# A change to a kernel

A Trainium2 kernel in raw Bass. Each change is traced through the code before it is run; then its result is given, and at the end why.

## The inputs

From the reference program:

~~~python
D_MODEL = 1024
BATCH = 1
SEQ = 256
DEPTH = 2
DEC_BATCH = 8
DEC_SEQ = 8
PAST_LEN = 1024
PAGE_SIZE = 128
N_A = DEPTH // 2
N_B = DEPTH - N_A
HEAD_DIM = 64
H_A = D_MODEL // HEAD_DIM
H_B = D_MODEL // HEAD_DIM
D_FF = ((8 * D_MODEL // 3 + 255) // 256) * 256
LORA_W = 64
LORA_A = 64
LORA_V = 32
LORA_G = 128
ATTN_BLOCK = 128
RMS_EPS = 1e-6
LNX_EPS = 64e-5
kernel_name = 'rwkv7_fox_yoco_macaron_step'
~~~

The reference program's inputs, by name, type and shape:

~~~text
x_prompt: float32 [1, 256, 1024]
x_sample: float32 [8, 8, 1024]
cache_k: float32 [80, 128, 16, 64]
cache_v: float32 [80, 128, 16, 64]
cache_logf: float32 [80, 128, 16]
state_wkv: float32 [1, 8, 16, 64, 64]
state_shift: float32 [1, 8, 1024]
page_table: int32 [8, 8]
ffn_norm: float32 [2, 2, 1024]
ffn_w_in: float32 [2, 2, 1024, 5632]
ffn_w_out: float32 [2, 2, 2816, 1024]
mix_norm: float32 [2, 1024]
rw_mu: float32 [1, 6, 1024]
rw_w_rkv: float32 [1, 3, 1024, 1024]
rw_w0: float32 [1, 1024]
rw_w1: float32 [1, 1024, 64]
rw_w2: float32 [1, 64, 1024]
rw_a0: float32 [1, 1024]
rw_a1: float32 [1, 1024, 64]
rw_a2: float32 [1, 64, 1024]
rw_v0: float32 [0, 1024]
rw_v1: float32 [0, 1024, 32]
rw_v2: float32 [0, 32, 1024]
rw_g1: float32 [1, 1024, 128]
rw_g2: float32 [1, 128, 1024]
rw_k_k: float32 [1, 1024]
rw_k_a: float32 [1, 1024]
rw_r_k: float32 [1, 16, 64]
rw_lnx_w: float32 [1, 1024]
rw_lnx_b: float32 [1, 1024]
rw_w_o: float32 [1, 1024, 1024]
kv_norm: float32 [1024]
w_kv: float32 [1024, 2048]
k_norm: float32 [64]
w_f: float32 [1024, 16]
b_f: float32 [16]
fox_w_q: float32 [1, 1024, 1024]
fox_q_norm: float32 [1, 64]
fox_w_o: float32 [1, 1024, 1024]
~~~

## The kernel

This version passes the check below. Parts that the changes do not touch are left out, as marked.

~~~python
from contextlib import ExitStack
import numpy as np
import concourse.bass as bass
from concourse import mybir
P = 128
D = 1024
DT = D // P
TP, BS, TS = 256, 8, 64
T = TP + TS
QS = TS // BS
H, HD = 16, 64
HP = H // 2
FF = 2816
FT = FF // P
PAST, PAGE = 1024, 128
PAGES = PAST // PAGE
C = 64
# ... lines 18 to 29 left out
PARAMS = ["ffn_norm", "mix_norm", "rw_mu", "rw_w0", "rw_a0", "rw_k_k", "rw_k_a", "rw_r_k",
          "rw_lnx_w", "rw_lnx_b", "kv_norm"]
PARAM_ROWS = {"ffn_norm": 4, "mix_norm": 2, "rw_mu": 6}
def plan_tiles():
    first, owner = {}, []
    def add(name, n, who="d"):
        first[name] = len(owner)
        owner.extend(who * n if len(who) == 1 else who)
    def ffn(n):
        if n != 2:
            add(f"norm_ffn{n}", 1, "a")
# ... lines 41 to 50 stand in the diff
    add("wa2", 2 * DT, "a")
    for q in range(1, 4):
        add(f"k.{q}", 2)
    add("shift_out", 2)
    add("r.0", 2, "a")
# ... lines 56 to 141 left out
def plan_slabs():
# ... lines 143 to 150 left out
    def ffn(n, slot):
        first_slab[f"up{n}"] = len(slabs)
        for j in range(FT + 12):
            slabs.append(((slot + j) % SLOTS, DT if j < FT or (j - FT) % 3 < 2 else FT - 2 * DT,
                          take((slot + j) % SLOTS)))
            if j == FT - 1:
                first_slab[f"down{n}"] = len(slabs)
# ... lines 158 to 173 left out
def const_arrays():
# ... lines 175 to 206 left out
    part, hd = i % C // H, i % H
# ... lines 208 to 215 left out
    at, out = {}, []
    n = 0
    for name, a in m.items():
        at[name] = (n, n + a.shape[1])
# ... lines 220 to 222 left out
def build(nc, A, O):
    first, owner = plan_tiles()
    def tl(name, m):
        return first[name] + m if name in first else first[f"{name}.{m // 2}"] + m % 2
    at, const_np = const_arrays()
    N_CONST = const_np.shape[1]
    freed = {"d": [0], "a": [0]}
# ... lines 230 to 232 left out
    row_of, rows = {}, 0
    for name in PARAMS:
        row_of[name] = rows
# ... lines 236 to 239 left out
    norms = ["ffn0", "mix0", "ffn1", "kv", "mix1", "ffn3"]
    split_norms = ["ffn0", "ffn1", "kv", "ffn2", "mix1", "ffn3"]
    with ExitStack() as ctx:
        def sb(name, shape, dt=F32):
            return ctx.enter_context(nc.sbuf_tensor(name, shape, dt))
        sems = {}
        def S(name):
            if name not in sems:
                sems[name] = ctx.enter_context(nc.semaphore(name))
            return sems[name]
        TW = DT * T
        h_f = sb("h", [P, TW])
        with nc.sbuf_tensor("xn", [P, TW], F32) as xn_f, nc.sbuf_tensor("ring", [P, 3, 2 * SLAB], F32) as ring, \
                nc.sbuf_tensor("arena", [P, 11 * TW], F32) as arena, nc.sbuf_tensor("extra", [P, 2048], F32) as extra:
            pass
        xn_r, ring_r, arena_r = sb("xn_r", [P, TW], F32R), sb("ring_r", [P, 3, 2 * SLAB], F32R), \
# ... lines 256 to 262 stand in the diff
        pt_sb = sb("pt_sb", [1, BS * PAGES], I32)
        ps = ctx.enter_context(nc.psum_tensor("ps", [P, 8, 512], F32))
        def feat(x):
            return x.rearrange("p (m t) -> p m t", m=DT)
        h, xn = feat(h_f[:, :]), feat(xn_f[:, :])
        def chunk(x, c):
            return x[:, :, c * C:(c + 1) * C]
        def A_(n):
            return feat(arena[:, n * TW:(n + 1) * TW])
        def AR_(n):
            return feat(arena_r[:, n * TW:(n + 1) * TW])
        def K(name):
            return const[:, at[name][0]:at[name][1]]
        def prm(name, m, row=0):
            r = row_of[name] + row * DT + m
            return par[:, r // P, r % P:r % P + 1]
        ident, ones, pair = K("ident"), K("ones"), K("pair")
# ... lines 280 to 284 left out
        eps, eps_ln, b_f = sm(1), sm(1), sm(1)
        omka = sm(DT)
        w_f = sm(DT * H).rearrange("p (k n) -> p k n", k=DT)
        shT = sm(DT * BS).rearrange("p (m b) -> p m b", m=DT)
# ... lines 289 to 303 left out
        xn_hi, xn_lo = feat(arena_r[:, o_xh:o_xh + TW]), feat(xn_r[:, :])
        x_hi = {n: xn_hi for n in split_norms}
        x_lo = {n: xn_lo for n in split_norms}
# ... lines 307 to 311 left out
        dve_freed = S("dve_freed_bank")
        act_freed = S("act_freed_bank")
        def bank(t, n=512, rows_=P):
            return ps[0:rows_, t % 8, 0:n]
# ... lines 316 to 325 left out
        def part(s, hi):
            slot, k, _ = slabs[s]
            return slot_(slot, True)[:, hi * SLAB:hi * SLAB + k * 256].rearrange("p (k m) -> p k m", k=k)
# ... lines 329 to 382 left out
        fstat = sb("fstat", [P, 2, 10])
# ... lines 384 to 386 left out
        def k_page(b, j):
            n = (b * PAGES + j) % K_BUFFERS
            return ring[:, n // 4, n % 4 * D:n % 4 * D + D]
# ... lines 390 to 393 left out
        k_feat = [arena[:, o7 + j * 2048:o7 + (j + 1) * 2048].rearrange("p (m t) -> p m t", m=HP) for j in range(2)]
        p_row = arena[:, o7 + 4096:o7 + 5184]
        p_T = arena[:, o7 + 5184:o7 + 6336].rearrange("p (g c) -> p g c", g=9)
        nfk_rep = arena[:, o7 + 6336:o7 + 7360]
        mask_new = arena[:, o7 + 7360:o7 + 7872].rearrange("p (b k) -> p b k", b=BS)
        o_two = arena[:, o7 + 7872:o7 + 8000]
        o_own = arena[:, o7 + 8000:o7 + 8256].rearrange("p (g d) -> p g d", g=4)
        s_new, sst = extra[:, 0:64], extra[:, 320:336]
        q_cur = [extra[:, 64:320], extra[:, 336:592]]
        nfk = extra[:, 640:1664].rearrange("p (b j h) -> p b j h", b=BS, j=PAGES)
        lfp = nfk
        FT_, LF = extra[0:H, 0:T], extra[0:H, T:2 * T]
# ... lines 406 to 418 stand in the diff
            turn_list += [(b, 1), (b, 2)] + ([(b - 1, PAGES)] if b else []) + [(b, j) for j in range(3, PAGES)]
            turn_list += [(b + 1, 0)] if b + 1 < BS else [(b, PAGES)]
        turn_at = {turned: n for n, turned in enumerate(turn_list)}
        def turn_bank(b, j, half):
            return PAGE_BANKS[(2 * turn_at[b, j] + half) % 4]
# ... lines 424 to 428 left out
        def _(sp):
            free_at = [None] * SLOTS
            def load(slot, pieces, frees):
                if free_at[slot]:
                    sp.wait_ge(*free_at[slot])
                for dst, src in pieces:
                    sp.dma_start(dst, src).then_inc(S(f"slab{slot}"), 16)
                free_at[slot] = frees
            def free_after(s, sem, value):
                free_at[slabs[s][0]] = (sem, value)
            def load_slab(s, src):
                load(slabs[s][0], [(raw(s), src)], None)
            def load_dense(name):
                for q in range(4):
# ... lines 443 to 452 stand in the diff
                        sp.wait_ge(tile_done, i * 8 + (base - 8 + 2 * j + 2))
                        src = w[:, bass.ds(i * 512 + (j // 2 * 256 + j % 2 * FF), 256)]
                        slot = slabs[s0 + j][0]
                        sp.dma_start(slab(slot, DT), src.rearrange("(k p) m -> p k m", p=P)
                                     ).then_inc(S(f"slab{slot}"), 16)
                for j in range(4):
                    free_after(s0 + j, tile_done, base + 32 + 2 * j + 2)
                for j in range(2):
                    load_slab(s0 + 20 + j, cols(w, 0, DT, 2560 + j * FF, 256))
                    free_after(s0 + 20 + j, tile_done, base + 40 + 2 * j + 2)
                for mp in range(4):
                    for s3 in range(3):
                        s = first_slab[f"down{n}"] + 3 * mp + s3
                        k0, k1 = 8 * s3, min(8 * s3 + 8, FT)
                        load_slab(s, cols(w_out[n], k0, k1, 256 * mp, 256))
                        if s3 < 2:
                            free_after(s, S("down_slab_used"), 8 * n + 2 * mp + s3 + 1)
# ... lines 470 to 502 stand in the diff
                 (tile_done, first["wa2"] + 2 * DT))
            sp.dma_start(g1, A["rw_g1"][0].rearrange("(k p) m -> p k m", p=P)).then_inc(S("gate_in"), 16)
            sp.dma_start(g2, A["rw_g2"][0]).then_inc(S("gate_in"), 16)
            for name in "krv":
                load_dense(name)
            load_slab(first_slab["wo"], cols(dense["wo"], 0, DT, 0, 256))
            def store_states(p):
                sp.wait_ge(act_freed, freed["a"][first[f"SS{p}"] + 2])
                sp.dma_start(O["wkv_sample"][0, :, 2 * p:2 * p + 2, :, :].rearrange("b e i j -> (e i) b j"),
                             state_out[p % 3].rearrange("p (b j) -> p b j", b=BS)).then_inc(S(f"state_out{p % 3}"), 16)
            free_at[0] = (dve_freed, freed["d"][first[f"Y{CHUNKS - 1}"] + 2])
# ... lines 514 to 533 left out
            sp.wait_ge(S("pt_in"), 16)
# ... lines 535 to 537 left out
            def load_k(b, j):
                G = b * PAGES + j
                if G >= K_BUFFERS:
                    sp.wait_ge(S("page_turned"), G - K_BUFFERS + 1)
                sp.dma_start(k_page(b, j), A["cache_k"][bass.ds(page_of(b, j), 1)].rearrange("a t h d -> (a t) (h d)")
                             ).then_inc(k_page_in(b, j)[0], 16)
            def load_v(b, j):
                if b:
                    sp.wait_ge(S("v_page_free"), (b - 1) * PAGES + j + 1)
                sp.dma_start(v_page(j), A["cache_v"][bass.ds(page_of(b, j), 1)].rearrange("a t h d -> (a t) (h d)")
                             ).then_inc(S(f"v_page{j}"), 16)
            sp.wait_ge(tile_done, first["down2"] + DT)
            for j in range(PAGES - 1):
                load_v(0, j)
            for q in range(3):
                sp.wait_ge(tile_done, first["q"] + 2 * q + 2)
                for j in range(4 * q, 4 * q + 4):
                    load_k(j // PAGES, j % PAGES)
            sp.wait_ge(S("page_space"), 1)
# ... lines 557 to 580 left out
        def _(pe):
            def begin(t):
                if t >= 8:
                    who = owner[t - 8]
                    pe.wait_ge({"d": dve_freed, "a": act_freed}[who], freed[who][t - 7])
            def end(mm):
                mm.then_inc(tile_done, 1)
            def split(s):
                pe.wait_ge(S("w_lo"), s + 1)
# ... lines 590 to 594 left out
            def dve_done(t):
                pe.wait_ge(dve_freed, freed["d"][t + 1])
            def act_done(t):
                pe.wait_ge(act_freed, freed["a"][t + 1])
            def norm(name):
                t = first["norm_" + name]
                begin(t)
                pe.wait_ge(S("squares"), norms.index(name) + 1)
                end(pe.matmul(bank(t, T), ones, root[:, :], start=True, stop=True))
            def gemm(name, x_hi, x_lo, ready=None, norm_name=None, parts=range(4)):
                for q in parts:
# ... lines 606 to 610 left out
                    for k, mt in order:
                        if k == 0:
                            begin(t + mt)
                        if ready and q == mt == 0:
                            if norm_name and k == DT - 1:
                                norm(norm_name)
                            pe.wait_ge(ready[0], ready[1] + k + 1)
                        mm = mm3(bank(t + mt, T), s, k, mt, x_hi[:, k, :], x_lo[:, k, :], k == 0, k == DT - 1)
                        if k == DT - 1:
# ... lines 620 to 625 stand in the diff
                d0 = freed["d"][base]
                xr = xn_ready(name)
                def up(j, k, mt):
                    mm = mm3(ps[:, (base + 2 * j + mt) % 8, 0:T], s0 + j % 4, k, mt, x_hi[name][:, k, :],
                             x_lo[name][:, k, :], k == 0, k == DT - 1)
# ... lines 631 to 636 stand in the diff
                    for k, mt in order:
                        if k == 0:
                            begin(base + 2 * j + mt)
                        if j == mt == 0:
                            if k == DT - 1 and n != 2:
                                norm(name)
                            pe.wait_ge(xr[0], xr[1] + k + 1)
                        up(j, k, mt)
                with pe.Fori(1, 5) as i:
                    for j in range(4):
                        pe.wait_ge(S("w_lo"), i * 4 + (s0 + j + 1))
                        order = [(k, mt) for k in range(DT) for mt in range(2)] if j == 0 else [
                            (k, mt) for mt in range(2) for k in range(DT)]
                        for k, mt in order:
                            if k == 0:
                                pe.wait_ge(dve_freed, i * 8 + (d0 + 2 * j + mt - 7))
# ... lines 653 to 660 left out
                for mp in range(4):
                    for s3 in range(3):
# ... lines 663 to 665 left out
                        for mt in range(2):
                            t = down + 2 * mp + mt
                            if s3 == 0:
                                begin(t)
                            for k in range(k0, k1):
                                if mp == mt == 0:
                                    pe.wait_ge(S("hid_split"), FT * n + k + 1)
                                mm = mm3(bank(t, T), s, k - k0, mt, hid_hi[:, k, :], hid_lo[:, k, :],
                                         k == 0, k == FT - 1)
                            if s3 == 2:
# ... lines 676 to 711 stand in the diff
            pe.wait_ge(S("rms_col"), 1)
            for g in range(2):
                pe.matmul(ps[:, t % 8, g * P:(g + 1) * P], rms_col[:, g:g + 1].to_broadcast([P, P]), ident,
                          start=True, stop=True)
            end(pe.matmul(ps[:, t % 8, 2 * P:T], rms_col[HD:P, 2:3].to_broadcast([HD, P]), ident[HD:P, HD:P],
                          start=True, stop=True))
            t = first["wa1"]
            begin(t)
# ... lines 720 to 747 left out
            def head_sums(name, src, ready):
                for m in range(DT):
                    t = first[name] + m
                    begin(t)
                    pe.wait_ge(ready, m + 1)
                    end(pe.matmul(bank(t, T), pair, src[:, m, :], start=True, stop=True))
            def head_totals(name, src, ready):
                t = first[name]
                begin(t)
                for m in range(DT):
                    pe.wait_ge(ready, m + 1)
                    g, c0 = m % 4 * 32, 2 - m // 4 * 2
# ... lines 760 to 818 left out
            def grams(name, src, c):
                def body(p, b_, q):
                    at = p * T + c * C
# ... lines 822 to 842 left out
            def variance(c):
# ... lines 844 to 846 left out
                for m in range(DT):
                    g, c0 = m % 4 * 32, 2 - m // 4 * 2
# ... lines 849 to 859 left out
            def inverse(c):
                lvs = levels(c)
                DT = DT_[c % 2]
                for n_lv, lv in enumerate(lvs):
                    prev = f"D{c}" if lv == lvs[0] else f"DD{c}_{lvs[n_lv - 1]}"
                    join = join_[join_count[c, lv] % 2]
# ... lines 866 to 986 left out
            pe.wait_ge(S("wf_in"), 32)
# ... lines 988 to 1048 left out
            def turn_probabilities(b):
# ... lines 1050 to 1057 left out
                pe.transpose(ps[0:TS, OUT, TURNED], p_row[:, PAST:PAST + TS], ident).then_inc(S("p_turned"), 1)
# ... lines 1059 to 1102 left out
            def unit_scores(b, u):
# ... lines 1104 to 1110 left out
                bk, c0 = SCORES + u // 2, u % 2 * 256
# ... lines 1112 to 1139 left out
            def turn_output(b):
                pe.wait_ge(S("o_own"), b * 2 + 2)
                pe.transpose(ps[:, OUT, TURNED], o_two, ident).then_inc(S("o_turned"), 1)
# ... lines 1143 to 1190 left out
        def _(act):
            def filled(t):
                act.wait_ge(tile_done, t + 1)
            def hi(s):
                slot, k, value = slabs[s]
                act.wait_ge(S(f"slab{slot}"), value)
                act.activation(part(s, 1), raw(s), ACT.Copy).then_inc(S("w_hi"), 1)
            def square(norm_name, m):
                i = norms.index(norm_name) * DT
                if m < 2:
                    act.wait_ge(S("squares"), norms.index(norm_name))
# ... lines 1202 to 1204 left out
            def high(name, m):
                act.activation(x_hi[name][:, m, :], h[:, m, :], ACT.Copy, scale=prm(*gain[name][:1], m, gain[name][1])
                               ).then_inc(S("xn_hi"), 1)
            def next_input(name, src, m):
                act.wait_ge(dve_freed, freed["d"][first[src] + m + 1])
# ... lines 1210 to 1212 left out
            def root_mean(name):
                t = first["norm_" + name]
                filled(t)
                act.activation(root[:, :], bank(t, T), ACT.Sqrt, bias=eps, scale=1.0 / D).then_inc(act_freed, 1)
# ... lines 1217 to 1222 left out
            def ffn(n):
                base, s0 = first[f"up{n}"], first_slab[f"up{n}"]
                d0 = freed["d"][base]
                def ups(i):
                    for j in range(4):
                        slot, _, value = slabs[s0 + j + 2]
                        act.wait_ge(S(f"slab{slot}"), i * 16 + value)
                        act.activation(part(s0 + j + 2, 1), raw(s0 + j + 2), ACT.Copy).then_inc(S("w_hi"), 1)
                        if i is peeled and j == 0 and n != 2:
                            root_mean(f"ffn{n}")
                        for mt in range(2):
                            if j % 2 == 0:
                                act.wait_ge(dve_freed, i * 8 + (d0 + 2 * j + mt + 1))
                                act.activation(sg[:, j + mt, :], sg[:, j + mt, :], ACT.Silu
                                               ).then_inc(S("silu_ready"), 1)
                            else:
                                act.wait_ge(dve_freed, i * 8 + (d0 + 2 * j + mt + 1))
                                f = 2 * (j // 2) + mt
                                act.activation(hid_hi[:, bass.ds(i * 4 + f, 1), :], hid[:, bass.ds(i * 4 + f, 1), :],
                                               ACT.Copy).then_inc(S("hid_hi"), 1)
                peeled = 0
                ups(peeled)
                with act.Fori(1, 5) as i:
                    ups(i)
                for j in range(2):
                    hi(s0 + 22 + j)
                    for mt in range(2):
                        if j == 0:
                            act.wait_ge(dve_freed, d0 + 40 + mt + 1)
                            act.activation(sg[:, mt, :], sg[:, mt, :], ACT.Silu).then_inc(S("silu_ready"), 1)
                        else:
                            act.wait_ge(dve_freed, d0 + 42 + mt + 1)
                            act.activation(hid_hi[:, 20 + mt, :], hid[:, 20 + mt, :], ACT.Copy
                                           ).then_inc(S("hid_hi"), 1)
                for mp in range(4):
                    for s3 in range(3):
                        s = first_slab[f"down{n}"] + 3 * mp + s3 + 2
                        if s < len(slabs) and (n, mp, s3) != (0, 3, 2):
                            hi(s)
                    if n < 3:
                        for m in (2 * mp, 2 * mp + 1):
                            next_input(("mix0", "kv", "mix1")[n], f"down{n}", m)
# ... lines 1265 to 1274 stand in the diff
            ffn(0)
            t = first["norm_mix0"]
            filled(t)
            act.activation(rms_col, bank(t, 3), ACT.Sqrt, bias=eps, scale=1.0 / D).then_inc(act_freed, 1)
            hi(first_slab["k"] + 1)
            def high_inputs(name):
                for m in range(DT):
                    act.wait_ge(S("xs_raw"), mixes.index(name) * DT + m + 1)
# ... lines 1283 to 1285 left out
            act.activation(root[0:HD, :], bank(first["wa1"], T, HD), ACT.Tanh)
            act.activation(root[HD:P, :], ps[HD:P, first["wa1"] % 8, 0:T], ACT.Copy).then_inc(act_freed, 1)
            hi(first_slab["k"] + 2)
            for m in range(DT):
                for e, (out, bias) in enumerate(((A_(6), "rw_w0"), (A_(7), "rw_a0"))):
# ... lines 1291 to 1296 left out
            for m in range(DT):
                act.wait_ge(dve_freed, freed["d"][tl("k", m) + 1])
# ... lines 1299 to 1306 left out
            act.wait_ge(dve_freed, freed["d"][first["kk_norm"] + 1])
            act.activation(root[:, :], rs[:, :], ACT.Sqrt).then_inc(S("kk_root"), 1)
# ... lines 1309 to 1328 left out
            act.activation(root[:, :], bank(first["g1"], T), ACT.Sigmoid).then_inc(act_freed, 1)
# ... lines 1330 to 1406 left out
            def head_roots(name, src_name, src, dst, sq_sem, norm_name, ahead=4, out=None):
                for q in range(4):
# ... lines 1409 to 1412 left out
                    for m in (2 * q, 2 * q + 1):
                        act.wait_ge(dve_freed, freed["d"][first[src_name] + m + 1])
                        act.activation(dst[:, m, :], src[:, m, :], ACT.Square).then_inc(S(sq_sem), 1)
                filled(first[name])
                act.activation(sg[:, 0, :] if out is None else out, bank(first[name], T), ACT.Sqrt, bias=eps,
                               scale=1.0 / HD).then_inc(act_freed, 1)
# ... lines 1419 to 1444 left out
            def fox_columns(hd):
                act.wait_ge(S("fox_turned"), hd + 1)
                act.activation(pT[:, hd % 2, :], ps[:, FOX, 0:3 * P], ACT.Copy).then_inc(S("fox_pT"), 1)
# ... lines 1448 to 1454 left out
            def out_high(m):
                act.wait_ge(S("fox_out"), m + 1)
                act.activation(oT_hi[:, m, 0:TP], oT[:, m, 0:TP], ACT.Copy).then_inc(S("o_hi"), 1)
            def past_forget(b, half):
# ... lines 1459 to 1462 left out
                elif not half:
                    act.wait_ge(dve_freed, freed["d"][first["q"] + DT])
# ... lines 1465 to 1510 left out
            act.activation(oT_hi[:, :, TP:T], oT[:, :, TP:T], ACT.Copy).then_inc(S("o_hi"), 1)
# ... lines 1512 to 1514 left out
        def _(dve):
# ... lines 1516 to 1520 left out
            def filled(t):
                dve.wait_ge(tile_done, t + 1)
            def free(ins, n=1):
                ins.then_inc(dve_freed, n)
            TT, TS_, STT, CP = dve.tensor_tensor, dve.tensor_scalar, dve.scalar_tensor_tensor, dve.tensor_copy
            def low(out, x, high):
                return TT(out, x, high.bitcast(F32), ALU.subtract)
            def lo(s):
                dve.wait_ge(S("w_hi"), s + 1)
                low(part(s, 0), raw(s), part(s, 1)).then_inc(S("w_lo"), 1)
# ... lines 1531 to 1534 left out
            def low_input(name, m):
                dve.wait_ge(S("xn_hi"), split_norms.index(name) * DT + m + 1)
                STT(x_lo[name][:, m, :], h[:, m, :], prm(gain[name][0], m, gain[name][1]),
                    x_hi[name][:, m, :].bitcast(F32), ALU.mult, ALU.subtract).then_inc(S("xn_split"), 1)
            def add_square(name, m):
                i = norms.index(name)
                dve.wait_ge(S("sq_ready"), i * DT + m + 1)
                if m == 0:
                    ins = CP(root[:, :], sg[:, 0, :])
                else:
                    dve.wait_ge(S("sq_added"), i * DT + m)
                    ins = TT(root[:, :], root[:, :], sg[:, m % 2, :], ALU.add)
                ins.then_inc(S("sq_added"), 1)
                if m == DT - 1:
                    dve.wait_ge(S("sq_added"), i * DT + DT)
                    dve.sem_inc(S("squares"), 1)
            def next_input(name, m):
                if name in gain:
                    low_input(name, m)
                add_square(name, m)
# ... lines 1555 to 1560 stand in the diff
                    ins = STT(xn[:, m, :], h[:, m, :], prm(param, m, 0), bank(t, T), ALU.mult, ALU.mult)
                    ins.then_inc(S("xn_raw"), 1)
                dve.wait_ge(S("xn_raw"), DT)
                dve.sem_inc(dve_freed, 1)
            def ffn(n):
                base, s0 = first[f"up{n}"], first_slab[f"up{n}"]
                def ups(i):
                    for j in range(4):
                        dve.wait_ge(S("w_hi"), i * 4 + (s0 + j + 3))
                        low(part(s0 + j + 2, 0), raw(s0 + j + 2), part(s0 + j + 2, 1)).then_inc(S("w_lo"), 1)
                        if i is peeled and j == 0 and n != 2:
                            inverse_root(f"ffn{n}")
                        if j % 2 == 0:
                            for mt in range(2):
                                dve.wait_ge(tile_done, i * 8 + (base + 2 * j + mt + 1))
                                b_ = (base + 2 * j + mt) % 8
# ... lines 1577 to 1582 left out
                        for mt in range(2):
                            f = 2 * (j // 2) + mt
                            dve.wait_ge(S("gate_scaled"), i * 4 + (n * FT + f + 1))
                            dve.wait_ge(tile_done, i * 8 + (base + 2 * j + mt + 1))
# ... lines 1587 to 1610 left out
                for mt in range(2):
                    dve.wait_ge(S("hid_hi"), n * FT + 20 + mt + 1)
                    low(hid_lo[:, 20 + mt, :], hid[:, 20 + mt, :], hid_hi[:, 20 + mt, :]).then_inc(S("hid_split"), 1)
                following = ("mix0", "kv", "mix1", None)[n]
                for mp in range(4):
# ... lines 1616 to 1619 left out
                    for m in (2 * mp, 2 * mp + 1):
                        filled(first[f"down{n}"] + m)
                        free(STT(h[:, m, :], bank(first[f"down{n}"] + m, T), 0.5, h[:, m, :], ALU.mult, ALU.add))
# ... lines 1623 to 1625 left out
                if following in gain:
                    low_input(following, DT - 2)
                    low_input(following, DT - 1)
                    lo(ahead)
                if following:
                    add_square(following, DT - 2)
                    add_square(following, DT - 1)
            dve.memset(eps, RMS_EPS).then_inc(S("eps_ready"), 1)
            dve.memset(eps_ln, LNX_EPS).then_inc(S("eps_ready"), 1)
# ... lines 1635 to 1653 stand in the diff
                add_square("ffn0", m)
            ffn(0)
            mixer_norm("mix_norm")
            xs_sample = xn[:, :, TP:T].rearrange("p m (b t) -> p m b t", b=BS)
            df = A_(0)
            df_s = df[:, :, TP:T].rearrange("p m (b t) -> p m b t", b=BS)
            for ms in (slice(0, 4), slice(4, DT)):
                TT(df[:, ms, 1:TP], xn[:, ms, 0:TP - 1], xn[:, ms, 1:TP], ALU.subtract)
                TS_(df[:, ms, 0:1], xn[:, ms, 0:1], -1.0, None, ALU.mult)
                TT(df_s[:, ms, :, 1:QS], xs_sample[:, ms, :, 0:QS - 1], xs_sample[:, ms, :, 1:QS], ALU.subtract)
                TT(df_s[:, ms, :, 0], shT[:, ms, :], xs_sample[:, ms, :, 0], ALU.subtract).then_inc(S("df_ready"), 1)
            def mixed(name, row, m, dst):
                return STT(dst[:, m, :], df[:, m, :], prm("rw_mu", m, mix_row[row]), xn[:, m, :], ALU.mult, ALU.add)
            def mixed_low(name, m):
                dve.wait_ge(S("xs_hi"), mixes.index(name) * DT + m + 1)
                x = mix_buf[name]
                low(AR_(x)[:, m, :], A_(x)[:, m, :], xs_hi[name][:, m, :]).then_inc(S("xs_split"), 1)
# ... lines 1671 to 1717 left out
            CP(shc[:, :, 1:BS + 1], xs_sample[:, :, :, QS - 1]).then_inc(S("shift_cols"), 1)
# ... lines 1719 to 1741 left out
            dve.reciprocal(rs[:, :], root[:, :]).then_inc(S("rn_ready"), 1)
# ... lines 1743 to 1758 left out
            dve.wait_ge(dve_freed, freed["d"][first["kk_rep"] + DT])
# ... lines 1760 to 1810 left out
            def first_blocks(c):
                kind = "s" if c == CHUNKS - 1 else "p"
                dve.wait_ge(dve_freed, freed["d"][first[f"BG{c}"] + 2])
# ... lines 1814 to 1822 left out
            def scaled(c):
# ... lines 1824 to 1828 left out
                dve.wait_ge(dve_freed, freed["d"][first[f"rep{c}"] + 4])
# ... lines 1830 to 1835 left out
            def wo_low(c):
                dve.wait_ge(S("wo_hi"), c + 1)
                low(chunk(AR_(9), c), chunk(Yf, c), chunk(AR_(3), c)).then_inc(S("wo_split"), 1)
            def inverse(c):
                lvs = levels(c)
                following = scan_inputs(slice((c + 1) * C, (c + 2) * C)) if c + 1 < CHUNKS else []
                dve.wait_ge(dve_freed, freed["d"][first[f"D{c}"] + 2])
                dve.wait_ge(S("DT_ready"), c + 1)
                for lv in lvs:
# ... lines 1845 to 1852 left out
                    dve.wait_ge(dve_freed, freed["d"][first[f"DDT{c}_{lv}"] + 2])
# ... lines 1854 to 1868 left out
            for c in range(CHUNKS):
# ... lines 1870 to 1893 left out
                if sample:
# ... lines 1895 to 1898 left out
                    for hf in range(2):
# ... lines 1900 to 1902 left out
                        dve.wait_ge(dve_freed, freed["d"][first["own_state"] + 2])
# ... lines 1904 to 1950 left out
            def logf_start():
# ... lines 1952 to 1954 left out
                dve.wait_ge(dve_freed, freed["d"][t + 1])
# ... lines 1956 to 1987 left out
            dve.sem_inc(dve_freed, DT)
# ... lines 1989 to 1995 left out
            dve.wait_ge(dve_freed, freed["d"][t + 1])
# ... lines 1997 to 2004 left out
            dve.wait_ge(dve_freed, freed["d"][first["v_tok"] + 6])
            ffn(2)
            def past_copies():
# ... lines 2008 to 2022 left out
                dve.wait_ge(dve_freed, freed["d"][t + 1])
# ... lines 2024 to 2060 left out
            dve.wait_ge(dve_freed, freed["d"][first["q_rep"] + DT])
            def fox_scored(hd):
                s, st = s_pr[hd % 2], fstat[:, hd % 2, :]
                dve.wait_ge(S("fox_scores"), hd + 1)
                TT(s[:, :], ps[:, FOX, 0:3 * P], K("causal"), ALU.add).then_inc(S("fox_scored"), 1)
# ... lines 2066 to 2076 left out
            def fox_out(m):
                dve.wait_ge(S("fox_values"), m + 1)
                CP(oT[:, m, 0:TP], ps[:, FOX, 0:TP]).then_inc(S("fox_out"), 1)
            def out_low(m):
                dve.wait_ge(S("o_hi"), m + 1)
                low(oT_lo[:, m, 0:TP], oT[:, m, 0:TP], oT_hi[:, m, 0:TP]).then_inc(S("o_split"), 1)
# ... lines 2083 to 2100 left out
            def probability_copy(b):
# ... lines 2102 to 2104 left out
                CP(p_T[0:TS, 8, :], ps[0:TS, OUT, TURNED]).then_inc(S("pT_own"), 1)
# ... lines 2106 to 2125 left out
            dve.wait_ge(dve_freed, freed["d"][first["q_rep"] + DT])
# ... lines 2127 to 2176 left out
            low(oT_lo[:, :, TP:T], oT[:, :, TP:T], oT_hi[:, :, TP:T]).then_inc(S("o_split"), 1)
            lo(first_slab["fo"] + 1)
            residual("fo", "ffn3")
            ffn(3)
            dve.wait_ge(dve_freed, freed["d"][first["down3"] + DT])
            y_tok = [arena[:, 3 * TW + j * D:3 * TW + (j + 1) * D] for j in range(3)]
            for g, n in ((0, P), (1, P), (2, TS)):
                for j in range(2):
                    t = first["y"] + 2 * g + j
                    filled(t)
# ... lines 2187 to 2192 stand in the diff
                pool.tensor_tensor(wa1_mu[:, :, j * HD:(j + 1) * HD], wa1[:, :, j * HD:(j + 1) * HD],
                                   par[:, 0, r:r + DT].unsqueeze(2).to_broadcast([P, DT, HD]), ALU.mult
                                   ).then_inc(S("lora_scaled"), 1)
            pool.wait_ge(dve_freed, freed["d"][first["shift_out"] + 2])
            rows_sh = arena[0:BS + 1, 3 * TW:3 * TW + D]
            pool.dma_start(O["shift_prompt"].rearrange("n b d -> (n b) d"), rows_sh[0:1, :]).then_inc(S("shift_stored"), 16)
            pool.dma_start(O["shift_sample"].rearrange("n b d -> (n b) d"), rows_sh[1:BS + 1, :]).then_inc(S("shift_stored"), 16)
            def state_in_(b):
                if b >= 2:
                    pool.wait_ge(tile_done, first[f"state_in{b // 2 - 1}"] + b % 2 + 1)
                pool.dma_start(state_in[b % 2][0:HD, :].rearrange("p (g j) -> p g j", g=H),
                               A["state_wkv"][0, b].rearrange("g i j -> i g j")).then_inc(S(f"state_in{b % 2}"), 16)
# ... lines 2205 to 2207 left out
            def joins(c, lvs):
                pool.wait_ge(dve_freed, freed["d"][first[f"BG{c}"] + 2])
# ... lines 2210 to 2224 left out
            pool.wait_ge(dve_freed, freed["d"][first["wkv_prompt"] + 2])
            for e in range(2):
                pool.dma_start(O["wkv_prompt"][0, 0].rearrange("(m e) i j -> e i m j", e=2)[e],
                               W_[e * HD:(e + 1) * HD, :, :]).then_inc(S("wkv_prompt_out"), 16)
# ... lines 2229 to 2240 left out
            pool.dma_start(O["logf_sample"].rearrange("b t h -> (b t) h"), lf_tok[0:TS, 2, :]).then_inc(S("logf_stored"), 16)
            for name, src in (("k", k_tok), ("v", v_tok)):
                for g in range(3):
                    pool.wait_ge(dve_freed, freed["d"][first[name + "_tok"] + 2 * g + 2])
# ... lines 2245 to 2248 left out
                    pool.dma_start(dst, src[0:P if g < 2 else TS, g, :]).then_inc(S(name + "_stored"), 16)
            pool.wait_ge(tile_done, first["logf_tok"] + 1)
            pool.wait_ge(S("pt_in"), 16)
            with pool.Fori(0, BS) as b:
                for j in range(PAGES):
                    page = pool.value_load(pt_sb[0:1, bass.ds(b * PAGES + j, 1)], min_val=0,
                                           max_val=A["cache_k"].shape[0] - 1)
                    pool.dma_start(lfp[:, bass.ds(b, 1), j, :].rearrange("p b h -> p (b h)"),
                                   A["cache_logf"][bass.ds(page, 1)].rearrange("a t h -> (a t) h")
                                   ).then_inc(S("lfp_in"), 16)
            for g in range(3):
                pool.wait_ge(dve_freed, freed["d"][first["y"] + 2 * g + 2])
                dst = (O["y_prompt"][0, g * P:(g + 1) * P] if g < 2 else O["y_sample"].rearrange("b t d -> (b t) d"))
                pool.dma_start(dst, arena[0:P if g < 2 else TS, 3 * TW + g * D:3 * TW + (g + 1) * D]
                               ).then_inc(S("y_stored"), 16)
            pool.wait_ge(S("shift_stored"), 32)
            pool.wait_ge(S("wkv_prompt_out"), 32)
            states_stored(pool)
            pool.wait_ge(S("logf_stored"), 32)
# ... lines 2268 to 2273 stand in the diff
        "rw_w_o", "kv_norm", "w_kv", "k_norm", "w_f", "b_f", "fox_w_q", "fox_q_norm", "fox_w_o"]
_OUTS = [("y_prompt", (1, TP, D)), ("y_sample", (BS, QS, D)), ("k_prompt", (1, TP, H, HD)),
         ("v_prompt", (1, TP, H, HD)), ("logf_prompt", (1, TP, H)), ("wkv_prompt", (1, 1, H, HD, HD)),
         ("shift_prompt", (1, 1, D)), ("k_sample", (BS, QS, H, HD)), ("v_sample", (BS, QS, H, HD)),
         ("logf_sample", (BS, QS, H)), ("wkv_sample", (1, BS, H, HD, HD)), ("shift_sample", (1, BS, D))]
def kernel(**inputs):
    import concourse.bacc as bacc
# ... lines 2281 to 2287 stand in the diff
        A[name] = nc.dram_tensor("in_" + name, a.shape, mybir.dt.from_np(a.dtype), kind="ExternalInput").ap()
    for name, shape in _OUTS:
        O[name] = nc.dram_tensor("out_" + name, shape, F32, kind="ExternalOutput").ap()
    build(nc, A, O)
    r = run_bass_kernel_spmd(nc, [arrays], core_ids=[0])
    return tuple(r.results[0]["out_" + name] for name, _ in _OUTS)
~~~

## The check

Each version is built for the chip and then run in the instruction-level simulator with its race detector on. The run must end, and the outputs must be finite and agree with the reference within bounds. A version can fail by a data race, a semaphore race, a deadlock, NaN or inf, wrong values, a read of memory that it has not written, or a refusal by the build. The simulator fills memory that was never written with NaN and refuses most reads of bytes that still belong to an earlier tile. The race detector takes semaphore waits and drains, with what follows from them, as order. Queue order serves between TensorE's matmuls and transposes, except in the row-tile case below; on another engine it does not order a compute instruction's write after an earlier compute instruction's read, whatever the distance. It also counts as data races, when nothing orders them, two engines on one PSUM bank and 32-partition quadrant, reads included; two matmuls from different row tiles of one tiling mode into one bank and quadrant; and two Pool instructions in which different Q7 cores both read or both write the same 16 partitions, the cores being counted from each operand's start partition. A wait on an engine's compute instruction covers its earlier compute instructions. Most reads of SBUF or PSUM bytes last written under another tensor's name are refused, padding included.

## Change 1, to the kernel above

~~~diff
--- before.py
+++ after.py
@@ -41,10 +41,9 @@
         add(f"up{n}", 2 * FT)
         add(f"down{n}", DT)
     add("x", DT)
-    add("params", 2)
-    add("shift_in", 1)
     ffn(0)
     add("norm_mix0", 1, "a")
+    add("shift_in", 1)
     add("rms_mix0", 1)
     add("wa1", 1, "a")
     add("k.0", 2)
@@ -256,7 +255,8 @@
             sb("arena_r", [P, 11 * TW], F32R)
         extra_r = sb("extra_r", [P, 2048], F32R)
         const = sb("const", [P, N_CONST])
-        par = sb("par", [P, 2, P])
+        par_f = sb("par", [P, 2 * P])
+        par = par_f[:, :].rearrange("p (a r) -> p a r", a=2)
         small = sb("small", [P, 800])
         s_pr = [sb("root", [P, 3 * P]), sb("rs", [P, 3 * P])]
         root, rs = (x[:, 0:T] for x in s_pr)
@@ -406,13 +406,16 @@
         lw = [extra[0:H, (2 + j) * T:(3 + j) * T] for j in range(4)]
         nF = extra_r[:, 1664:2048]
         head_pick = extra_r[:, 608:608 + H]
-        N_PARAM_DMAS = sum(2 if row_of[n] < P < row_of[n] + PARAM_ROWS.get(n, 1) * DT else 1 for n in PARAMS) + 4
+        FIRST_CONST = at["ones"][1]
         join_count, n_join = {}, 0
         for c in range(CHUNKS):
             for lv in levels(c):
                 join_count[c, lv] = n_join
                 n_join += 1
-        PAGE_BANKS, SCORES, FOX, OUT = (7, 0, 1, 2), 3, 5, 6
+        q_bank = first["q"] % 8
+        PAGE_BANKS = [(q_bank + n) % 8 for n in (5, 6, 7, 0)]
+        SCORES, FOX, OUT = q_bank + 1, (q_bank + 3) % 8, (q_bank + 4) % 8
+        assert SCORES < 7
         TURNED, OWN = slice(256, 384), slice(384, 384 + TS)
         turn_list = [(0, 0)]
         for b in range(BS):
@@ -443,10 +446,12 @@
                     s = first_slab[name] + q
                     load_slab(s, cols(dense[name], 0, DT, 256 * q, 256))
                     free_after(s, tile_done, tl(name, 2 * q + 1) + 1)
-            def load_ffn(n):
+            def load_ffn(n, between=None):
                 base, s0 = first[f"up{n}"], first_slab[f"up{n}"]
                 w = w_in[n]
                 for j in range(4):
+                    if j == 2 and between:
+                        between()
                     load_slab(s0 + j, cols(w, 0, DT, j // 2 * 256 + j % 2 * FF, 256))
                 with sp.Fori(1, 5) as i:
                     for j in range(4):
@@ -470,33 +475,18 @@
                         else:
                             free_after(s, tile_done, first[f"down{n}"] + 2 * mp + 2)
             xt = arena[:, 3 * TW:3 * TW + 3 * D].rearrange("p (g d) -> p g d", g=3)
-            sp.dma_start(const[:, :], A["const"]).then_inc(S("const_in"), 16)
+            sp.dma_start(const[:, 0:FIRST_CONST], A["const"][:, 0:FIRST_CONST]).then_inc(S("const_in"), 16)
             for g in range(2):
                 sp.dma_start(xt[:, g, :], A["x_prompt"][0, g * P:(g + 1) * P, :]).then_inc(S("x_in"), 16)
             sp.dma_start(xt[0:TS, 2, :], A["x_sample"].rearrange("b t d -> (b t) d")).then_inc(S("x_in"), 16)
-            prow = arena[:, 5 * TW:5 * TW + 2 * P].rearrange("p (g d) -> p g d", g=2)
-            for name in PARAMS:
-                n = PARAM_ROWS.get(name, 1) * DT
-                flat = A[name]
-                dims = "abc"[:len(flat.shape)]
-                if len(dims) > 1:
-                    flat = flat.rearrange(" ".join(dims) + " -> (" + " ".join(dims) + ")")
-                flat = flat.rearrange("(r c) -> r c", c=P)
-                r0 = row_of[name]
-                for a, b in ((r0, min(r0 + n, P)), (max(r0, P), r0 + n)):
-                    if a < b:
-                        sp.dma_start(prow[a % P:a % P + b - a, a // P, :], flat[a - r0:b - r0, :]
-                                     ).then_inc(S("param_in"), 16)
-            for j, src in enumerate((A["k_norm"], A["fox_q_norm"][0])):
-                for e in range(2):
-                    r = row_of["head_norms"] + j
-                    sp.dma_start(prow[r % P:r % P + 1, 1, e * HD:(e + 1) * HD],
-                                 src.rearrange("(a d) -> a d", a=1)).then_inc(S("param_in"), 16)
-            sp.dma_start(arena[0:BS, 6 * TW:6 * TW + D], A["state_shift"][0]).then_inc(S("shift_in"), 16)
-            sp.dma_start(w_f, A["w_f"].rearrange("(k p) n -> p k n", p=P)).then_inc(S("wf_in"), 16)
-            sp.dma_start(b_f[0:H, :], A["b_f"].rearrange("(h a) -> h a", a=1)).then_inc(S("wf_in"), 16)
-            sp.dma_start(pt_sb[:, :], A["page_table"].rearrange("(a b) n -> a (b n)", a=1)).then_inc(S("pt_in"), 16)
-            load_ffn(0)
+            sp.dma_start(par_f[:, 0:rows], A["params"]).then_inc(S("param_in"), 16)
+            def other_consts():
+                sp.dma_start(const[:, FIRST_CONST:], A["const"][:, FIRST_CONST:]).then_inc(S("const_in"), 16)
+                sp.dma_start(arena[0:BS, 6 * TW:6 * TW + D], A["state_shift"][0]).then_inc(S("shift_in"), 16)
+                sp.dma_start(w_f, A["w_f"].rearrange("(k p) n -> p k n", p=P)).then_inc(S("wf_in"), 16)
+                sp.dma_start(b_f[0:H, :], A["b_f"].rearrange("(h a) -> h a", a=1)).then_inc(S("wf_in"), 16)
+                sp.dma_start(pt_sb[:, :], A["page_table"].rearrange("(a b) n -> a (b n)", a=1)).then_inc(S("pt_in"), 16)
+            load_ffn(0, other_consts)
             load(LORA, [(wa1[:, :, 0:64], A["rw_w1"][0].rearrange("(k p) m -> p k m", p=P)),
                         (wa1[:, :, 64:128], A["rw_a1"][0].rearrange("(k p) m -> p k m", p=P)),
                         (wa2[0:HD, :], A["rw_w2"][0]), (wa2[HD:P, :], A["rw_a2"][0])],
@@ -620,6 +610,32 @@
                             end(mm)
             def xn_ready(name):
                 return S("xn_split"), split_norms.index(name) * DT
+            def one_pass(j, s_hi, x, ready=None, start=False, stop=False):
+                base = first["up0"] + 2 * j
+                for k in range(DT):
+                    if ready:
+                        pe.wait_ge(S(ready), k + 1)
+                    for mt in range(2):
+                        if start and k == 0:
+                            begin(base + mt)
+                        if stop and k == DT - 1 and j == mt == 0:
+                            norm("ffn0")
+                        mm = pe.matmul(ps[:, (base + mt) % 8, 0:T], part(j, s_hi)[:, k, mt * P:(mt + 1) * P], x[:, k, :],
+                                       start=start and k == 0, stop=stop and k == DT - 1)
+                        if stop and k == DT - 1:
+                            end(mm)
+            def first_slabs():
+                high, low = x_hi["ffn0"], x_lo["ffn0"]
+                pe.wait_ge(S("w_hi"), 1)
+                one_pass(0, 1, high, "xn_hi", start=True)
+                pe.wait_ge(S("w_lo"), 1)
+                one_pass(0, 0, high)
+                pe.wait_ge(S("w_hi"), 2)
+                one_pass(1, 1, high, start=True)
+                one_pass(0, 1, low, "xn_split", stop=True)
+                pe.wait_ge(S("w_lo"), 2)
+                one_pass(1, 0, high)
+                one_pass(1, 1, low, stop=True)
             def ffn(n):
                 name = f"ffn{n}"
                 base, s0 = first[f"up{n}"], first_slab[f"up{n}"]
@@ -631,6 +647,10 @@
                     if k == DT - 1:
                         end(mm)
                 for j in range(4):
+                    if n == 0 and j < 2:
+                        if j == 0:
+                            first_slabs()
+                        continue
                     split(s0 + j)
                     order = [(k, mt) for k in range(DT) for mt in range(2)] if j == 0 else [
                         (k, mt) for mt in range(2) for k in range(DT)]
@@ -676,36 +696,32 @@
                                 end(mm)
                         if s3 < 2:
                             mm.then_inc(S("down_slab_used"), 1)
-            prow = arena[:, 5 * TW:5 * TW + 2 * P].rearrange("p (g d) -> p g d", g=2)
             xt = arena[:, 3 * TW:3 * TW + 3 * D].rearrange("p (g d) -> p g d", g=3)
             pe.wait_ge(S("const_in"), 16)
+            pe.wait_ge(S("x_in"), 32)
+            for m in range(DT):
+                t = first["x"] + m
+                begin(t)
+                for g in range(2):
+                    pe.transpose(ps[:, t % 8, g * P:(g + 1) * P], xt[:, g, m * P:(m + 1) * P], ident)
             pe.wait_ge(S("x_in"), 48)
             for m in range(DT):
                 t = first["x"] + m
-                begin(t)
-                for g, n in ((0, P), (1, P), (2, TS)):
-                    mm = pe.transpose(ps[:, t % 8, g * P:g * P + n], xt[0:n, g, m * P:(m + 1) * P],
-                                      ident[0:n, 0:n])
-                end(mm)
-            pe.wait_ge(S("param_in"), 16 * N_PARAM_DMAS)
-            t = first["params"]
+                end(pe.transpose(ps[:, t % 8, TP:T], xt[0:TS, 2, m * P:(m + 1) * P], ident[0:TS, 0:TS]))
+            ffn(0)
+            t = first["norm_mix0"]
             begin(t)
-            end(pe.transpose(bank(t, P), prow[:, 0, :], ident))
-            begin(t + 1)
-            end(pe.transpose(bank(t + 1, rows - P), prow[0:rows - P, 1, :], ident[0:rows - P, 0:rows - P]))
+            pe.wait_ge(S("squares"), norms.index("mix0") + 1)
+            for g, c0 in enumerate((0, P, T - P)):
+                mm = pe.matmul(ps[:, t % 8, g:g + 1], root[:, c0:c0 + P], ones[:, 0:1], start=True, stop=True)
+            end(mm)
+            pe.wait_ge(S("const_in"), 32)
             pe.wait_ge(S("shift_in"), 16)
             t = first["shift_in"]
             begin(t)
             for m in range(DT):
                 mm = pe.transpose(ps[:, t % 8, m * BS:(m + 1) * BS],
                                   arena[0:BS, 6 * TW + m * P:6 * TW + (m + 1) * P], ident[0:BS, 0:BS])
-            end(mm)
-            ffn(0)
-            t = first["norm_mix0"]
-            begin(t)
-            pe.wait_ge(S("squares"), norms.index("mix0") + 1)
-            for g, c0 in enumerate((0, P, T - P)):
-                mm = pe.matmul(ps[:, t % 8, g:g + 1], root[:, c0:c0 + P], ones[:, 0:1], start=True, stop=True)
             end(mm)
             t = first["rms_mix0"]
             begin(t)
@@ -1265,10 +1281,13 @@
                         if n == 0 and mp == 2:
                             act.activation(fstat[:, 0, 0:1], eps, ACT.Sqrt)
             act.wait_ge(S("eps_ready"), 2)
-            hi(0)
-            act.wait_ge(dve_freed, freed["d"][first["params"] + 2])
+            act.activation(fstat[:, 0, 0:1], eps, ACT.Sqrt)
+            act.wait_ge(S("param_in"), 16)
             for m in range(DT):
+                act.wait_ge(dve_freed, freed["d"][first["x"] + m + 1])
                 high("ffn0", m)
+                if m == 3:
+                    hi(0)
             hi(1)
             for m in range(DT):
                 square("ffn0", m)
@@ -1555,6 +1574,8 @@
             def mixer_norm(param):
                 dve.wait_ge(act_freed, freed["a"][first["norm_mix0"] + 1])
                 dve.reciprocal(rms_col, rms_col).then_inc(S("rms_col"), 1)
+                filled(first["shift_in"])
+                free(CP(shT.rearrange("p m b -> p (m b)"), bank(first["shift_in"], DT * BS)))
                 t = first["rms_mix0"]
                 filled(t)
                 for m in range(DT):
@@ -1635,19 +1656,14 @@
             for m in range(DT):
                 filled(first["x"] + m)
                 free(CP(h[:, m, :], bank(first["x"] + m, T)))
-            dve.wait_ge(dve_freed, freed["d"][first["x"] + DT])
-            t = first["params"]
-            filled(t)
-            free(CP(par[:, 0, :], bank(t, P)))
-            filled(t + 1)
-            free(CP(par[:, 1, 0:rows - P], bank(t + 1, rows - P)))
-            dve.wait_ge(dve_freed, freed["d"][t + 2])
+            dve.wait_ge(S("param_in"), 16)
             link(TS_(omka, par[:, row_of["rw_k_a"] // P, row_of["rw_k_a"] % P:row_of["rw_k_a"] % P + DT],
                      -1.0, 1.0, ALU.mult, ALU.add))
-            filled(first["shift_in"])
-            free(CP(shT.rearrange("p m b -> p (m b)"), bank(first["shift_in"], DT * BS)))
+            dve.wait_ge(dve_freed, freed["d"][first["x"] + DT])
+            for m in range(4):
+                low_input("ffn0", m)
             lo(0)
-            for m in range(DT):
+            for m in range(4, DT):
                 low_input("ffn0", m)
             lo(1)
             for m in range(DT):
@@ -2187,6 +2203,7 @@
                     free(CP(y_tok[g][0:n, j * 512:(j + 1) * 512], bank(t, 512, n)))
         @block.gpsimd
         def _(pool):
+            pool.wait_ge(S("param_in"), 16)
             pool.wait_ge(S(f"slab{LORA}"), low_rank[1])
             for j, row in enumerate(("w", "a")):
                 r = row_of["rw_mu"] + mix_row[row] * DT
@@ -2268,6 +2285,10 @@
             pool.wait_ge(S("k_stored"), 48)
             pool.wait_ge(S("v_stored"), 48)
             pool.wait_ge(S("y_stored"), 48)
+def param_rows(inputs):
+    rows = [np.reshape(inputs[name], (-1, P)) for name in PARAMS]
+    rows += [np.tile(np.reshape(inputs[name], (1, HD)), 2) for name in ("k_norm", "fox_q_norm")]
+    return np.ascontiguousarray(np.concatenate(rows, 0).T)
 _INS = ["x_prompt", "x_sample", "cache_k", "cache_v", "cache_logf", "state_wkv", "state_shift", "page_table",
         "ffn_norm", "ffn_w_in", "ffn_w_out", "mix_norm", "rw_mu", "rw_w_rkv", "rw_w0", "rw_w1", "rw_w2",
         "rw_a0", "rw_a1", "rw_a2", "rw_g1", "rw_g2", "rw_k_k", "rw_k_a", "rw_r_k", "rw_lnx_w", "rw_lnx_b",
@@ -2281,7 +2302,9 @@
     from concourse.bass_utils import run_bass_kernel_spmd
     nc = bacc.Bacc("TRN2", target_bir_lowering=False, num_devices=1)
     arrays, A, O = {}, {}, {}
-    given = {name: np.ascontiguousarray(inputs[name]) for name in _INS}
+    given = {name: np.ascontiguousarray(inputs[name]) for name in _INS
+             if name not in PARAMS + ["k_norm", "fox_q_norm"]}
+    given["params"] = param_rows(inputs)
     given["const"] = const_arrays()[1]
     for name, a in given.items():
         arrays["in_" + name] = a
~~~

### Trace

**1. Hunks, in order.**
- Tile plan: `params` (2 tiles) is dropped and `shift_in` moves after `norm_mix0`. Tiles and banks after it shift.
- `par` becomes a 3-D view of `par_f`.
- `PAGE_BANKS`, `SCORES`, `FOX`, `OUT` now derive from `first["q"] % 8`.
- SP: `const` is loaded by two DMAs on `const_in`. `params` comes by one DMA on `param_in`. `other_consts` runs between slabs 1 and 2.
- PE: `one_pass` and `first_slabs` replace slabs 0 and 1 of ffn0. x transposes are split, with waits `x_in` 32 then 48. The `shift_in` transposes move after ffn0.
- ACT: a Sqrt on `fstat`, then `high` waits per x tile.
- DVE: the `shT` copy moves into `mixer_norm`, and `low_input` is reordered.
- Pool: gains a wait on `param_in`.
- Host: `param_rows` builds the transposed parameter array.

**2. Tile numbers.** With DT=8: x is 0..7, `norm_ffn0` is 8, up0 is 9..52, down0 is 53..60, `norm_mix0` is 61, `shift_in` is 62, `rms_mix0` is 63. Does the issue order on PE agree? After `ffn(0)` PE issues `norm_mix0`, then `shift_in`, then `rms_mix0`. DVE frees `shift_in` with `free(CP(shT...` before the `dve.sem_inc(dve_freed, 1)` for rms. Both counters follow the plan.

**3. Fox banks.** The plan loses two tiles, so q moves down two banks. The old constants (7,0,1,2), 3, 5, 6 fit q_bank 2. At q_bank 0 the formulas give (5,6,7,0), 1, 3, 4. Scores use SCORES and SCORES+1, so 1 and 2: no overlap. The rest of the bank arithmetic is left out.

**4. `first_slabs` accumulation.** j=0 uses tiles 9, 10 (banks 1, 2); j=1 uses 11, 12 (banks 3, 4); `norm` uses bank 0. Does one group's start clear another's bits? Each open group has its own bank, so no. Products for each j are high·high, low·high, high·low, with start on the first pass and stop on the last. At j=0, k=7, mt=0 `norm("ffn0")` ends tile 8 before tiles 9 and 10 end; 11 and 12 follow. `tile_done` order holds.

**5. Deadlock around the first slabs.** ACT does `high` 0..3, `hi(0)`, `high` 4..7, `hi(1)`, squares. DVE does `low_input` 0..3, `lo(0)`, 4..7, `lo(1)`, `add_square`. PE needs `xn_hi` 8, `w_lo` 1, `w_hi` 2, `xn_split` 8, `squares` 1, `w_lo` 2. ACT and DVE need x tiles, `param_in`, slabs and each other here, and no wait points back to PE's up tiles. No cycle.

**6. Parameters.** `param_rows` concatenates PARAMS in order, then two tiled head norms, transposed to [128, rows]. The reader is `par[:, r // P, r % P]`, which is column r of `par_f`. Rows: 32+16+48+8·8=160 plus two head norms, 162, under 256. ACT, DVE and Pool each wait `param_in` 16, a single DMA. Correct, and the multi-DMA count is gone with its constant.

**7. `const_in`.** SP issues:
`sp.dma_start(const[:, 0:FIRST_CONST], ...).then_inc(S("const_in"), 16)`
and later, inside `other_consts`,
`sp.dma_start(const[:, FIRST_CONST:], ...).then_inc(S("const_in"), 16)`.
Between them stand x loads, `params` and slabs 0 and 1. Does SP wait anywhere between? At the first loads `free_at` is None, so `load` waits on nothing. Both DMAs can be in flight together. PE has `pe.wait_ge(S("const_in"), 16)`, and then reads `ident`. Could that 16 be made of other increments? The Trainium skill's DMA page says up to 16 engines each post +1 when their own share lands, and that with two in-flight DMAs on one semaphore, a wait for the first multiple can pass before the first DMA has fully landed. Here, for example, 12 increments of the first and 4 of the second reach 16. Queue placement does not help: the same page says completion is not FIFO per issuing engine. In the earlier version `const_in` had one DMA, so 16 was its full count.

**8. `x_in`.** Three DMAs, for g=0, 1 and the sample, all go on `x_in` back to back with no wait. The earlier PE waited only for 48, the full total. The new first loop follows `pe.wait_ge(S("x_in"), 32)` and reads `xt[:, 0, :]` and `xt[:, 1, :]`. Could the third DMA supply part of 32? It is in flight beside the others, and moves only 64 partitions, so 16+10+6 is possible. Nothing printed separates the three. The later wait for 48 comes after the reads. This is a second instance of step 7, and the more immediate: the three transfers are adjacent on the queue.

**9. Neighbouring semaphores.** `wf_in` is waited at 32, its total; `pt_in`, `shift_in` and `param_in` each have one DMA. The waits at 32 and 48 on `const_in` and `x_in` are complete totals and safe. Only the two partial waits are exposed.

**10. `shift_in` source bytes.** `arena[0:BS, 6 * TW:6 * TW + D]` is now read after ffn0. Does ffn0 write words 15360..16383 of the arena on those partitions, through `hid` or `hid_hi`? The lines that place these are left out. The old ACT `high` waited only on `params`, while the shift transposes followed, which suggests `xn_hi` does not cover them. For `hid` nothing printed decides.

**11. `xn_hi` against `xt`.** `high("ffn0", m)` now runs once x tile m is copied, while PE may still transpose sample columns of later m. Whether `o_xh` touches words 7680..10751 is left out, so this also stays undecided.

**12. `mixer_norm` and `fstat`.** The `shT` copy writes before `df` reads it, separated by later waits on the rms tile and `xn_raw`; a wait on `xn_raw` covers earlier DVE instructions. The new ACT Sqrt on `fstat` follows `eps_ready` 2 and writes a scratch element. `ident` for `shift_in` was in the first constants; the wait for `const_in` 32 stands before it.

**13. Weighing.** Arithmetic, banks and tile order hold up. The new partial waits of steps 7 and 8 are thresholds that increments of different in-flight DMAs can meet, present on every schedule and met at the very start of PE's program. The arena questions of steps 10 and 11 rest on unseen lines and come later. If the simulator posts each DMA's 16 in queue order and its detector accepts that, the version could still pass. The forecast is a semaphore race on `const_in` or `x_in`.

Verdict before the run: it fails with a semaphore race (chance of passing: 30 in 100).

### Result

The version failed with a semaphore race.

~~~text
SemaphoreRace: SP (I-59) increments semaphore 103:const_in from 16 to 32 and is not ordered after PE (I-2368)'s wait for it >= 16, which can be met by SP (I-52) (incremented it to 16) and also by this update: on hardware the wait may pass after either.
~~~

## Trying a fix

Step 7 found it: PE (I-2368) waits for `const_in` at 16, while SP (I-52) and SP (I-59), which takes it from 16 to 32, are both in flight. Step 8's wait for `x_in` at 32 has the same slip. The later DMA of each needs its own semaphore.

~~~diff
--- before.py
+++ after.py
@@ -479,8 +479,8 @@
             for g in range(2):
                 sp.dma_start(xt[:, g, :], A["x_prompt"][0, g * P:(g + 1) * P, :]).then_inc(S("x_in"), 16)
-            sp.dma_start(xt[0:TS, 2, :], A["x_sample"].rearrange("b t d -> (b t) d")).then_inc(S("x_in"), 16)
+            sp.dma_start(xt[0:TS, 2, :], A["x_sample"].rearrange("b t d -> (b t) d")).then_inc(S("x_sample_in"), 16)
             sp.dma_start(par_f[:, 0:rows], A["params"]).then_inc(S("param_in"), 16)
             def other_consts():
-                sp.dma_start(const[:, FIRST_CONST:], A["const"][:, FIRST_CONST:]).then_inc(S("const_in"), 16)
+                sp.dma_start(const[:, FIRST_CONST:], A["const"][:, FIRST_CONST:]).then_inc(S("const_rest_in"), 16)
                 sp.dma_start(arena[0:BS, 6 * TW:6 * TW + D], A["state_shift"][0]).then_inc(S("shift_in"), 16)
                 sp.dma_start(w_f, A["w_f"].rearrange("(k p) n -> p k n", p=P)).then_inc(S("wf_in"), 16)
@@ -705,5 +705,5 @@
                 for g in range(2):
                     pe.transpose(ps[:, t % 8, g * P:(g + 1) * P], xt[:, g, m * P:(m + 1) * P], ident)
-            pe.wait_ge(S("x_in"), 48)
+            pe.wait_ge(S("x_sample_in"), 16)
             for m in range(DT):
                 t = first["x"] + m
@@ -716,5 +716,5 @@
                 mm = pe.matmul(ps[:, t % 8, g:g + 1], root[:, c0:c0 + P], ones[:, 0:1], start=True, stop=True)
             end(mm)
-            pe.wait_ge(S("const_in"), 32)
+            pe.wait_ge(S("const_rest_in"), 16)
             pe.wait_ge(S("shift_in"), 16)
             t = first["shift_in"]
~~~

Every printed wait now asks for the full total of its semaphore: 16 on `const_in`, 32 on `x_in`, 16 on each new one, so no other DMA can help to meet it. Two more semaphores are needed, likely within the 256 on the core, of which some are reserved. A left-out wait for `x_in` at 48 would hang, though the printed PE wait looks like the only one. The larger risk is a fault hidden so far, in the arena bytes of steps 10 and 11. Chance of passing: 80 in 100.

The patched version passed the check.

The pass confirms that the two new semaphores clear the race, that no left-out wait for `x_in` at 48 hangs, and that the arena bytes raise no fault in the simulator; the patched version was not run on a chip. The patch cures the fault, adds no order beyond what the two waits were meant to give, and keeps the change whole. The `x_in` hunks were not tested alone. "Every printed wait" is too wide: `pe.wait_ge(S("w_hi"), 1)` is below its total.

## Why change 1 failed

The deciding rule is on the Trainium skill's DMA page: the engines of a DMA post their +1 separately, so two DMAs in flight on one semaphore can fill each other's count. A chip could therefore transpose with an incompletely landed `ident`: real harm. Before the change one DMA fed `const_in`, and PE waited for 48, all of `x_in`.

The trace in hindsight. Step 7 decided it, and its example of 12 plus 4 making 16 holds. The fault of step 8, the `x_in` wait for 32 of 48, is of the same kind; the message does not name it, and the patched version removes it through `x_sample_in`. Steps 3, 10 and 11 rested in part on left-out lines. Step 12 takes `ident` to lie inside `FIRST_CONST`, an order that is not printed. The patched version keeps the code of steps 10 to 12 apart from the waits that the patch renames, so the simulator found no fault there.

To carry over. When a load is split or a wait is lowered to a part of a semaphore's total, check whether another DMA increments the same semaphore and is ordered neither after the wait nor after the increments that the wait counts. If so, reaching the count does not prove that the data the wait was meant for has landed.
